# A change to a kernel

A Trainium2 kernel in raw Bass. Each change is traced through the code before it is run; then its result is given, and at the end why.

## The inputs

From the reference program:

~~~python
D_MODEL = 1024
BATCH = 1
SEQ = 256
DEPTH = 2
RMS_EPS = 1e-6
D_FF = 2816
SSD_WIDTH = D_MODEL
SSD_HEADDIM = 64
SSD_HEADS = SSD_WIDTH // SSD_HEADDIM
SSD_GROUPS = 2
SSD_HPG = SSD_HEADS // SSD_GROUPS
SSD_STATE = 128
SSD_CONV = 5
SSD_CHUNK = 128
SSD_XBC = SSD_WIDTH + 2 * SSD_GROUPS * SSD_STATE
MLA_HEADS = 8
MLA_Q_LORA = D_MODEL // 4
MLA_KV_LORA = D_MODEL // 8
MLA_NOPE = 64
MLA_ROPE = 32
MLA_QK = MLA_NOPE + MLA_ROPE
MLA_V = 64
MLA_WIDTH = MLA_HEADS * MLA_V
ROPE_BASE = 10000.0
ATTN_BLOCK = 128
CONV_WIDTH = D_MODEL // 2
CONV_GROUPS = 8
CONV_K = 3
D_MIX = SSD_WIDTH + MLA_WIDTH + CONV_WIDTH
IN_SIZES = (SSD_WIDTH, SSD_XBC, 2 * SSD_HEADS, MLA_Q_LORA, MLA_KV_LORA, MLA_ROPE, CONV_WIDTH, CONV_WIDTH, CONV_WIDTH)
D_IN = SSD_WIDTH + SSD_XBC + 2 * SSD_HEADS + MLA_Q_LORA + MLA_KV_LORA + MLA_ROPE + 3 * CONV_WIDTH
A_HEADS = 8
A_HEAD_DIM = 64
A_V_DIM = 2 * A_HEAD_DIM
A_WIDTH = A_HEADS * A_V_DIM
B_HEADS = 8
B_QK_DIM = 64
B_V_DIM = 128
CHUNK = 64
def setup_inputs(seed=0):
    out = dict(first_inputs(seed))
    for name, value in second_inputs(seed + 1).items():
        if name != "x":
            out[name + "_2"] = value
    return out
def setup_inputs(seed=0):
    import zlib
    import numpy as np
    out = dict(_drawn_inputs(seed))
    spreads = {}
    factors = {'mla_q_head_norm': 2.903,
     'norm_g_2': 7.29,
     'q_norm_g_2': 8.0,
     'k_norm_g_2': 8.0,
     'lambda_qk_2': 4.959,
     'attn_norm_g_2': 8.0,
     'conv_b_2': 31.373,
     'igate_b_2': 64.0,
     'mlstm_norm_g_2': 8.0}
    for name, (base, spread) in spreads.items():
        noise = np.random.default_rng([zlib.crc32(name.encode()), seed]).standard_normal(out[name].shape)
        drawn = base * np.exp(spread * noise) if base else spread * noise
        out[name] = __import__('jax').numpy.asarray(drawn.astype(out[name].dtype))
    for name, factor in factors.items():
        out[name] = (out[name] * factor).astype(out[name].dtype)
    return out
~~~

## The kernel

This version passes the check below. Parts that the changes do not touch are left out, as marked.

~~~python
from contextlib import ExitStack
import concourse.bass as bass
import numpy as np
from concourse import mybir
F32 = mybir.dt.float32
F32R = mybir.dt.float32r
I32 = mybir.dt.int32
ALU = mybir.AluOpType
ACT = mybir.ActivationFunctionType
AX = mybir.AxisListType
D = 1024
S = 256
# ... lines 13 to 17 left out
BLK = 1024
HALF = 3.1415925
STAGES = [("ffn", 0, 1), ("mix", 0), ("ffn", 0, 2), ("ffn", 1, 1), ("mix", 1), ("ffn", 1, 2),
          ("hyb", 0), ("hyb", 1)]
LAST = len(STAGES)
# ... lines 23 to 34 left out
    at, out = 0, {}
# ... lines 36 to 50 left out
    mk = np.concatenate([le, np.ones((128, 128), np.float32), le], 1) / np.float32(8)
# ... lines 52 to 67 left out
class Signals:
# ... lines 69 to 78 left out
        for key in keys:
# ... lines 80 to 82 left out
    def up(self, name, *keys):
        return self._step(name, 1, keys)
    def landed(self, name, *keys):
        return self._step(name, 16, keys)
    def at(self, name, key):
        if self.known:
            return self.sem(name), self.value[name, key]
        return self.sem(name), 1
# ... lines 91 to 98 left out
    def wait_ge(self, sem, value):
        if self.met.get(id(sem), 0) < value:
            self.eng.wait_ge(sem, value)
            self.met[id(sem)] = value
# ... lines 103 to 105 left out
    def then_inc(self, sem, n):
        return self
    def wait_ge(self, sem, value):
        return self
# ... lines 110 to 114 left out
    def __init__(self, key, name, l, ks, step, c0, w, kind, src, pairs=None, after=()):
        self.key, self.name, self.l, self.c0, self.w = key, name, l, c0, w
        self.kind, self.src, self.pairs, self.after = kind, src, pairs, after
        self.parts = [ks[at:at + step] for at in range(0, len(ks), step)]
        self.pair = None
# ... lines 120 to 145 left out
TABLE = {
    "decay0": "exp", "decay3": "log", "ex": "exp", "sc": "exp", "seg": "exp", "cn_a": "sqrt", "conv_silu": "silu",
# ... lines 148 to 151 left out
NEVER = 1 << 60
TAKES = {name: 1 for name in ("flip_x flip_lat flip_mo flip_ys flip_hb flip_oa flip_h flip_u rows cn_a cn_b qkt sc pt cum ex xs btk "
# ... lines 154 to 156 left out
LEAD = {
    "ffn": {},
    "mix": {"qk": 300, "mla_head": 60, "rope1": 300, "decay": -50, "states": 60, "segment": 30, "finish": 100, "flips": 30, "conv": 60, "conv2": 100, "evicted": 60},
    "hyb": {"hq": -200, "diff_head": 150, "sums": -100, "chain": 200, "hb_t": 30, "u": -200, "rows": -50, "hb": 200, "pair": 200, "hconv": -200, "bz": 30, "evicted": -50},
}
RULE = {"ffn": (400, 30, 60), "mix": (440, 100, 60), "hyb": (420, 30, 0)}
def plain(phase):
    if phase[0] == "flip":
# ... lines 165 to 173 left out
class Order:
    def __init__(self, stages):
        self.phases, self.blocks, self.lins = [], [], {}
        self.pairs, self.held, self.freed = [(0, 1), (2, 3), (4, 5)], [], {}
        self.stages, self.chains = stages, []
        self.at = {e: 0 for e in "PAVG"}
        self.ends, self.split_ends, self.owed, self.table = {}, {j: 0 for j in range(NSPLIT)}, [], None
        self.small, self.taken, self.empty = (6, 7), 0, {}
# ... lines 182 to 188 stand in the diff
        for c in (4, 6):
            self.add("flip", "x", 0, c, 2)
        self.add("split", 2)
        for n in range(2):
# ... lines 193 to 196 left out
        self.go(self.steps([("evict", ("up", 0, 1)), [("setup2",)], *([("rope", x)] for x in range(5))]))
        for i, st in enumerate(stages):
# ... lines 199 to 205 left out
        while self.turn(NEVER):
            pass
        assert not self.chains
        self.add("end")
    def add(self, *phase, since=0):
        self.phases.append(phase)
        name = plain(phase)
        if TABLE.get(name, self.table) != self.table:
            self.table = TABLE[name]
            self.at["A"] += 130
        if name == "tbanks":
            self.small = phase[1]
        since = max(since, self.room(name))
        first = 0
        for step in WORK.get(name, "").split():
            self.at[step[0]] = max(since, self.at[step[0]]) + int(step[1:])
            since = self.at[step[0]] + HOP[step[0]]
            if step[0] == "A":
                first = first or since
        for b in self.next_small(name):
            self.empty[b] = first if name == "seg" else since
        self.taken += TAKES.get(name, 0)
        self.ends[phase] = since
        if phase[0] == "evict":
            self.held.remove(self.lins[phase[1]].pair)
            self.freed[self.lins[phase[1]].pair] = since
        return since
# ... lines 233 to 274 left out
    def turn(self, limit):
        best, when, first = None, NEVER, NEVER
        for c in list(self.chains):
# ... lines 278 to 280 left out
            elif c.group is not None:
                s = max(c.ready, self.at[self.engine(c)], self.room(plain(c.group[0])))
                if s - c.lead < first:
                    best, when, first = c, s, s - c.lead
# ... lines 285 to 330 left out
    def block(self, lin, when):
# ... lines 332 to 379 left out
    tails = {i: {"ffn": "down", "mix": "wout", "hyb": "wo"}[st[0]] for i, st in enumerate(STAGES)}
# ... lines 381 to 400 left out
    def mix(self, i, l):
# ... lines 402 to 404 left out
        def lin(name, c0, w=512, kind="tok", more=(), after=(), pairs=None):
# ... lines 406 to 408 left out
        def rows():
# ... lines 410 to 554 left out
    def hyb(self, i, l):
        self.banks([(4, 5), (6, 7)], (0, 1, 2, 3))
        self.add("hyb_load", i)
        def lin(name, c0, n=(), kind="tok", w=512, step=2, after=()):
# ... lines 559 to 561 left out
        def rows():
# ... lines 563 to 579 left out
        def pair(p):
# ... lines 581 to 681 left out
class Kernel:
    def __init__(self, nc, ctx, io, order):
        self.nc, self.ctx, self.io = nc, ctx, io
        self.sig = Signals(nc, ctx)
        self.order = order
        self.blocks, self.lins = order.blocks, order.lins
        self.w_at, at = [], 0
        for lin, kk, _, _ in self.blocks:
            self.w_at.append(at)
            at += 128 * len(kk) * lin.w
        self.bank, self.stats, self.stat_at = {}, {}, {}
# ... lines 693 to 700 left out
    def arena(self, name, shape, at, dt=F32, base=None):
# ... lines 702 to 707 left out
    def allocate(self):
        self.top = (self.nc.sbuf_base + 31) // 32 * 32
        self.X = self.fixed("X", [128, 2, D])
        self.xn_at = self.top
# ... lines 712 to 716 left out
        self.RAW = self.fixed("RAW", [128, NRAW, BLK])
# ... lines 718 to 737 left out
        self.PS = [self.ctx.enter_context(self.nc.psum_tensor(f"bank{i}", [128, 512], F32)) for i in range(8)]
        mk = lambda n, s, a, dt=F32, base=None: self.arena(n, s, a, dt, base)
# ... lines 740 to 742 left out
        self.QTQ, _ = mk("QTQ", [96, 8, S], 0)
        self.QTK, _ = mk("QTK", [96, 8, S], 16384)
# ... lines 745 to 752 left out
        self.QKX, _ = mk("QKX", [128, 3104], m)
# ... lines 754 to 756 left out
        self.LN, _ = mk("LN", [128, 2, 2, 128], m)
# ... lines 758 to 764 left out
        self.RS, _ = mk("RS", [128, S], m)
# ... lines 766 to 773 left out
        self.SQ1, _ = mk("SQ1", [128, 1536], 8192)
# ... lines 775 to 778 left out
        self.ET, _ = mk("ET", [128, 4, 512], 32768)
# ... lines 780 to 785 left out
        self.YT, _ = mk("YT", [128, 2, D], 0, base=self.xn_at)
# ... lines 787 to 790 left out
        self.IFT, _ = mk("IFT", [16, S], x)
        self.PT2, h = mk("PT2", [128, 2, 384], h)
        self.T2, _ = mk("T2", [128, 2, 2, 2, 64], h)
# ... lines 794 to 799 left out
        self.VA, _ = mk("VA", [128, 2, D], h)
        self.BX, h = mk("BX", [128, 8, 260], h)
        self.HTB, _ = mk("HTB", [128, 4096], h, F32R)
        self.BC, h = mk("BC", [128, 8, S], h)
        self.VB, h = mk("VB", [128, 2, 8, 130], h)
        self.GB, _ = mk("GB", [128, 2, D], h)
# ... lines 806 to 808 left out
        self.BO, h = mk("BO", [128, 2, D], h)
        self.GA, _ = mk("GA", [128, 2, D], h)
        self.BZ, h = mk("BZ", [128, 2, D], h)
        self.SQB, _ = mk("SQB", [128, 2, D], h)
        self.E2, h = mk("E2", [128, 3, 384], h)
# ... lines 814 to 819 stand in the diff
    def row(self, name, l, n):
        at = ROW_AT[name, l]
        return self.ROW[:, at:at + n]
    def squares(self, t):
# ... lines 824 to 826 left out
        key = (kind, key[0], *key[2:])
        if key not in self.stats:
# ... lines 829 to 836 left out
    def split_of(self, j):
        lin, kk = self.blocks[j][:2]
        size = len(kk) * lin.w
        return self.RAW[:, j % NRAW, 0:size], self.WH[:, j % NSPLIT, 0:size], self.WL[:, j % NRAW, 0:size]
# ... lines 841 to 853 left out
    def gain(self, src, i, c):
        l = self.layer(i) if i < LAST else 0
# ... lines 856 to 869 left out
    def rows_of(self, src, c):
# ... lines 871 to 875 left out
        else:
            of = {"x": self.X, "mo": self.MO, "ys": self.XS, "hb": self.BO, "oa": self.QH, "u": self.GA}[src]
# ... lines 878 to 881 left out
    def x_added(self, i, n, t):
        if i == 0:
            return self.sig.at(f"x_in{n}{t}", 0)
        return self.sig.at("dve_out", ((self.order.tails[i - 1], i - 1, n), t))
BY_ACT = {"gate", "sm", "z", "uq", "ukv", "if", "bv", "aqk", "va", "bo", "ga", "az", "bz", "gb"}
class PE:
    def __init__(self, k, e):
        self.k, self.e, self.w = k, e, Waits(e)
        self.up, self.at, self.now = k.sig.up, k.sig.at, k.sig.now
        self.tset, self.nt = (6, 7), 0
# ... lines 892 to 899 stand in the diff
        }
        for name, *a in self.k.order.phases:
            if name in do:
                do[name](*a)
    def tbanks(self, banks):
# ... lines 905 to 911 left out
        self.k.bank[key] = b
        self.bank_free(b)
        self.emptied[b] = (name, event)
        return b, self.k.PS[b]
    def tr(self, out, in_, rows=128):
        return self.e.transpose(out, in_, self.k.EYE[0:rows, 0:rows])
# ... lines 918 to 926 stand in the diff
        _, hi, lo = k.split_of(j)
# ... lines 928 to 943 stand in the diff
                                      last and n == len(kk) - 1)
            m.then_inc(*self.up("block", j))
        if last:
# ... lines 947 to 952 stand in the diff
            name = "ys" if c < 8 else "mo" if c < 12 else "cn"
        self.w.wait_ge(*self.at("left", (name, src[1], c)))
    def products(self, lin, half, xh, xl, hi, lo, st, en):
        ps = self.k.PS[lin.pair[half]]
        if st:
            self.bank_free(lin.pair[half])
        if lin.kind == "tok":
            o, s = ps[:, 0:lin.w], slice(128 * half, 128 * half + 128)
            self.mm(o, xh[:, s], hi, st, False)
            self.mm(o, xl[:, s], hi, False, False)
            return self.mm(o, xh[:, s], lo, False, en)
        if lin.kind == "thin":
            o = ps[0:16, 0:256]
            self.mm(o, hi, xh, st, False)
            self.mm(o, hi, xl, False, False)
            return self.mm(o, lo, xh, False, en)
        for f in range(2):
            o, fs = ps[:, 256 * f:256 * f + 256], slice(256 * half + 128 * f, 256 * half + 128 * f + 128)
            self.mm(o, hi[:, fs], xh, st and f == 0, False)
            self.mm(o, hi[:, fs], xl, False, False)
            m = self.mm(o, lo[:, fs], xh, False, en)
        return m
    def flip(self, src, i, c0, n):
# ... lines 976 to 981 stand in the diff
            elif src == "h":
                w.wait_ge(*self.at("dve_out", (("up", i, c0 // 4), t)))
            elif src == "lat":
                w.wait_ge(*self.at("lat_act", (i, t, "y")))
# ... lines 986 to 995 left out
        for c in range(n):
            for t in range(2):
                m = self.tr(ps[:, 256 * c + 128 * t:256 * c + 128 * t + 128], rows[c][t])
        m.then_inc(*self.up("flip", (src, i, c0)))
    def rows(self, i):
        k, w = self.k, self.w
        dst = k.RBC if STAGES[i][0] == "mix" else k.RBC2
        b, ps = self.tbank(("rows", i), "rows_act", i)
        w.wait_ge(*self.at("const6", 0))
        w.wait_ge(*self.at("rows_dve", i))
        for t in range(2):
            m = self.mm(ps[:, 128 * t:128 * t + 128], k.ONE, dst[:, 1, 128 * t:128 * t + 128], t == 0, True)
        m.then_inc(*self.up("rows_pe", i))
    def cn_a(self, i):
# ... lines 1010 to 1013 left out
        for c in range(4):
            m = self.mm(ps[32 * c:32 * c + 32, 0:256], k.BLK64[:, 0:128:4], k.CH[:, c, :], True, True)
        m.then_inc(*self.up("cn_pe", (i, "var")))
    def cn_b(self, i, c):
# ... lines 1018 to 1020 left out
        self.mm(ps[:, 0:256], k.SPREAD[32 * c:32 * c + 32, :], k.RS[32 * c:32 * c + 32, :], True, True).then_inc(
            *self.up("cn_pe", (i, c)))
    def qkt(self, i, g):
# ... lines 1024 to 1032 left out
    def sc(self, i, h):
# ... lines 1034 to 1039 left out
    def pt(self, i, h):
# ... lines 1041 to 1047 left out
    def pv(self, i, h):
# ... lines 1049 to 1060 left out
    def cum(self, i):
# ... lines 1062 to 1106 left out
    def state(self, i, d, g):
# ... lines 1108 to 1111 left out
        self.mm(ps[:, :], k.BTK[:, d, 128 * g:128 * g + 128], k.XDD[:, 512 * g:512 * g + 512], True, True).then_inc(
            *self.up("state_pe", (i, d, g)))
    def fin(self, i, t, g):
# ... lines 1115 to 1117 left out
        self.mm(ps[:, :], k.XC[:, 10 + g, 128 * t:128 * t + 128], k.STT[:, g, :], True, True).then_inc(
# ... lines 1119 to 1122 left out
        b, bank = self.tbank(("seg", i, n), "et_act", (i, n))
# ... lines 1124 to 1180 left out
    def msc(self, i, p):
# ... lines 1182 to 1185 left out
        for st, (at, t0, wd) in enumerate(((0, 0, 256), (256, 128, 128))):
            for x in range(2):
                rows = slice(64 * x, 64 * x + 64)
# ... lines 1189 to 1192 left out
    def mse(self, i, h):
# ... lines 1194 to 1203 left out
        self.mm(ps[:, 256:384], k.LB[:, 128:256], frm.to_broadcast([128, 128]), False, True).then_inc(*self.up("mse_pe", (i, h)))
# ... lines 1205 to 1222 left out
        for c0, c1, q0, k1 in ((0, 128, 0, 128), (128, 384, 128, 256)):
# ... lines 1224 to 1236 left out
    def av(self, i, h):
# ... lines 1238 to 1241 left out
        for t in range(2):
            for kt in range(t + 1):
                m = self.mm(ps[:, 128 * t:128 * t + 128], k.PT2[:, h % 2, 128 * (t + kt):128 * (t + kt) + 128],
                            k.VA[:, kt, 128 * h:128 * h + 128], t == 0 and kt == 0, kt == t)
        m.then_inc(*self.up("av_pe", (i, h)))
class Scalar:
    def __init__(self, k, e):
        self.k, self.e, self.w = k, e, Waits(e)
        self.up, self.at, self.now = k.sig.up, k.sig.at, k.sig.now
    def program(self):
        do = {
            "setup": self.setup, "setup2": self.setup2, "split": self.split, "flip": self.flip, "rows": self.rows,
            "evict": self.evict, "xsq": self.xsq, "rope": self.rope, "conv": self.conv, "conv2": self.conv2, "conv_silu": self.conv_silu,
            "decay": self.decay, "lat_sq": self.lat_sq, "lat_y": self.lat_y, "cn_sq": self.cn_sq, "cn_a": self.cn_a,
            "cn_split": self.cn_split, "qk_sq": self.qk_sq, "qkt": self.qkt, "sc": self.sc, "pt": self.pt, "mo_sq": self.mo_sq, "cum": self.cum,
# ... lines 1257 to 1261 left out
        for name, *a in self.k.order.phases:
            if name in do:
                do[name](*a)
    def act(self, out, in_, func, **k):
        return self.e.activation(out, in_, func, **k)
    def setup(self):
        k = self.k
        self.e.dma_start(k.EYE, k.io["CST"][:, 0:128]).then_inc(*k.sig.landed("const0", 0))
        self.e.dma_start(k.COL[:, :], k.io["COLP"]).then_inc(*k.sig.landed("const1", 0))
# ... lines 1271 to 1273 left out
    def setup2(self):
        self.w.wait_ge(*self.at("const2", 0))
    def split(self, j):
        k, w = self.k, self.w
# ... lines 1278 to 1283 stand in the diff
        self.act(hi, raw, ACT.Copy).then_inc(*self.up("hi", j))
    def flip(self, src, i, c0, n):
        k, w = self.k, self.w
        ps = k.PS[k.bank["flip", src, i, c0]]
        hi, _ = k.left("y" if src in ("mo", "ys") else src)
        w.wait_ge(*self.at("flip", (src, i, c0)))
        if src in ("h", "u"):
            m = self.act(hi[:, c0:c0 + n, :].rearrange("p c s -> p (c s)"), ps[:, 0:256 * n], ACT.Copy)
        else:
            for c in range(n):
                m = self.act(hi[:, c0 + c, :], ps[:, 256 * c:256 * c + 256], ACT.Copy, scale=k.gain(src, i, c0 + c))
        m.then_inc(*self.up("left_hi", (src, i, c0)))
    def rows(self, i):
# ... lines 1297 to 1299 left out
        self.act(dst[:, 0, :], k.PS[k.bank["rows", i]][:, 0:256], ACT.Copy).then_inc(*self.up("rows_act", i))
        w.wait_ge(*self.now("rows_act"))
        self.act(dst[:, 1, :], dst[:, 0, :], ACT.Square).then_inc(*self.up("rows_act", (i, "sq")))
    def xsq(self, i, n):
        k, w = self.k, self.w
        for t in range(2):
# ... lines 1306 to 1308 left out
            self.act(k.JUNK[:, :], k.X[:, t, 512 * n:512 * n + 512], ACT.Square,
# ... lines 1310 to 1317 left out
    def evict(self, key):
        k, w = self.k, self.w
        if key[0] not in BY_ACT:
            return
        name, i = key[0], key[1]
        lin = k.lins[key]
        made = [self.at("half", key), self.at("block", lin.blocks[-1])] if name != "if" else []
        if name == "if":
            w.wait_ge(*self.at("block", lin.blocks[-1]))
            self.act(k.IFT[:, :], k.PS[lin.pair[0]][0:16, 0:256], ACT.Copy).then_inc(*self.up("act_out", (key, 0), (key, 1)))
# ... lines 1328 to 1330 left out
        for t in range(2):
            ps = k.PS[lin.pair[t]][:, 0:lin.w]
            r = k.rstd(i, t)
            w.wait_ge(*made[t])
            if name == "gate":
                j = key[2]
                if j >= 2:
                    w.wait_ge(*self.at("dve_out", (("up", i, j - 2), t)))
# ... lines 1339 to 1373 left out
    def conv(self, i, g, c):
        k, w, l = self.k, self.w, self.k.layer(i)
        ch = 4 * g + c
        w.wait_ge(*self.at("dve_out", (("xbc", i, g), c // 2)))
        self.act(k.XC[:, ch, :], k.XBG[:, g % 2, c, 0:256], ACT.Identity, scale=k.col("ssd_conv_w", l, ch),
                 bias=k.col("ssd_conv_b", l, ch)).then_inc(*self.up("conv_tap", (i, g, c)))
    def conv2(self, i, c):
        k, w, l = self.k, self.w, self.k.layer(i)
        w.wait_ge(*self.at("dve_out", (("pr", i), c // 2)))
        self.act(k.CW[:, c, :], k.PR[:, c, 0:256], ACT.Copy, scale=k.col("conv_w", l, c)).then_inc(*self.up("conv_tap", (i, c)))
# ... lines 1384 to 1406 left out
    def lat_y(self, i, t):
# ... lines 1408 to 1412 left out
        self.act(k.MP[:, t, 1, 0:128], k.SM[:, t, 288:416], ACT.Copy, scale=s2).then_inc(*self.up("lat_act", (i, t, "y")))
    def cn_sq(self, i):
        k, w = self.k, self.w
        for h in range(2):
            w.wait_ge(*self.at("dve_out", (("yc", i), h)))
        self.act(k.CH[:, :, :], k.CW[:, :, :], ACT.Square).then_inc(*self.up("cn_act", (i, "sq")))
    def cn_a(self, i):
        k, w = self.k, self.w
        w.wait_ge(*self.at("cn_pe", (i, "var")))
        self.act(k.RS[:, :], k.PS[k.bank["cn", i]][:, 0:256], ACT.Copy, scale=1.0 / 64, bias=EPS).then_inc(
# ... lines 1423 to 1425 left out
    def cn_split(self, i, c):
        k, w = self.k, self.w
        hi, _ = k.left("y")
        w.wait_ge(*self.at("cn_dve", (i, c)))
        self.act(hi[:, 12 + c, :], k.CW[:, c, :], ACT.Copy, scale=k.col("conv_out_norm", k.layer(i), c)).then_inc(
# ... lines 1431 to 1433 left out
        for key in ((("uq", i, 0), t), (("uq", i, 1), t), (("ukv", i, 0), t), (("ukv", i, 1), t)):
# ... lines 1435 to 1437 left out
    def qkt(self, i, g):
# ... lines 1439 to 1443 left out
        self.act(o, k.PS[k.bank["qkt", i, g]][0:96, :], ACT.Copy, scale=scale).then_inc(*self.up("qkt_act", (i, g)))
    def sc(self, i, h):
# ... lines 1446 to 1454 left out
    def pt(self, i, h):
# ... lines 1456 to 1459 left out
        self.act(k.MPT[:, h % 2, :, :].rearrange("p a s -> p (a s)"), k.PS[k.bank["pt", i, h]][:, :], ACT.Copy).then_inc(*self.up("pt_act", (i, h)))
    def mo_sq(self, i, t):
        k, w = self.k, self.w
        w.wait_ge(*self.at("mo_dve", (i, "half", 1)))
        self.act(k.MOQ[:, t, :], k.MO[:, t, :], ACT.Square).then_inc(*self.up("mo_act", (i, t)))
    def cum(self, i):
# ... lines 1466 to 1471 left out
        self.act(k.LBH[:, :], ps[:, :], ACT.Copy).then_inc(*self.up("cum_act", i))
# ... lines 1473 to 1476 left out
    def xs(self, i, t, c):
        k, w = self.k, self.w
        w.wait_ge(*self.at("xs_pe", (i, t, c)))
        self.act(k.XS[:, t, 128 * c:128 * c + 512], k.PS[k.bank["xs", i, t, c]][:, :], ACT.Copy).then_inc(
            *self.up("xs_act", (i, t, c)))
    def btk(self, i):
        k, w = self.k, self.w
        w.wait_ge(*self.at("btk_pe", i))
        self.act(k.BTK[:, :, :].rearrange("p t n -> p (t n)"), k.PS[k.bank["btk", i]][:, :], ACT.Copy).then_inc(
            *self.up("btk_act", i))
    def cbm(self, i):
        k, w = self.k, self.w
        w.wait_ge(*self.at("cbm_pe", i))
        self.act(k.CB[:, :, :, :].rearrange("p t g s -> p (t g s)"), k.PS[k.bank["cbm", i]][:, :], ACT.Copy).then_inc(
            *self.up("cbm_act", i))
    def state(self, i, d, g):
# ... lines 1493 to 1496 left out
        self.act(k.STT[:, g, :], k.PS[k.bank["state", i, d, g]][:, :], ACT.Copy).then_inc(*self.up("state_act", (i, d, g)))
# ... lines 1498 to 1510 left out
    def fin_norm(self, i, t, g):
# ... lines 1512 to 1514 left out
        self.act(xs, xs, ACT.Copy, scale=st).then_inc(*self.up("fin_act", (i, t, g, "y")))
    def hconv(self, i, c):
        k, w, l = self.k, self.w, self.k.layer(i)
        w.wait_ge(*self.at("dve_out", (("bqk", i, c // 4), c % 4 // 2)))
# ... lines 1519 to 1525 left out
    def chain(self, i, x):
# ... lines 1527 to 1530 left out
        elif x == 6:
            w.wait_ge(*self.at("chain_dve", (i, "mt")))
            self.act(k.LB[:, :], k.G2[:, 3, :], ACT.Copy).then_inc(*self.up("chain_act", (i, 6)))
# ... lines 1534 to 1551 left out
    def qkf(self, i, j, c):
        k, w = self.k, self.w
        w.wait_ge(*self.at("qkf_pe", (i, j, c)))
        self.act(k.QT2[:, 8 * j + c:8 * j + c + 2, :].rearrange("p a s -> p (a s)"), k.PS[k.bank["qkf", i, j, c]][:, :],
                 ACT.Copy).then_inc(*self.up("qkf_act", (i, j, c)))
# ... lines 1557 to 1562 left out
    def mn(self, i, h):
        k, w = self.k, self.w
        w.wait_ge(*self.at("mn_pe", (i, h)))
        self.act(k.HB[:, :, h, 0:129], k.PS[k.bank["mn", i, h]][:, 0:260].rearrange("p (t x) -> p t x", t=2)[:, :, 0:129],
                 ACT.Copy).then_inc(*self.up("mn_act", (i, h)))
# ... lines 1568 to 1574 left out
    def as_(self, i, h):
# ... lines 1576 to 1582 left out
        for r in range(2):
            for t, c0, c1 in ((0, 0, 128), (1, 128, 384)):
                at = 4 * h + 2 * t + r
                m = self.act(k.PA[:, h % 2, r, c0:c1], k.PS[k.bank["as", i, h, r]][:, c0:c1], ACT.Exp, bias=mx[:, 2 * r + t:2 * r + t + 1],
                             scale=scq[:, 8 * t + g + r:8 * t + g + r + 1], accum_out=sm[:, at:at + 1])
            m.then_inc(*self.up("as_act", (i, h, r)))
    def at_(self, i, h):
# ... lines 1590 to 1593 left out
        self.act(k.PT2[:, h % 2, :], k.PS[k.bank["at", i, h]][:, 0:384], ACT.Copy).then_inc(*self.up("at_act", (i, h)))
    def av(self, i, h):
# ... lines 1596 to 1598 left out
        self.act(k.QH[:, :, 128 * h:128 * h + 128], k.PS[k.bank["av", i, h]][:, 0:256].rearrange("p (t x) -> p t x", t=2), ACT.Copy).then_inc(
# ... lines 1600 to 1607 left out
class Vector:
    def __init__(self, k, e):
        self.k, self.e, self.w = k, e, Waits(e)
        self.up, self.at, self.now = k.sig.up, k.sig.at, k.sig.now
    def program(self):
        do = {
            "setup": self.setup, "setup2": self.setup2, "split": self.split, "flip": self.flip, "rows_x": self.rows_x,
            "evict": self.evict, "rstd": self.rstd, "rope": self.rope, "conv": self.conv, "conv2": self.conv2,
            "decay": self.decay, "lat_var": self.lat_var, "cn_a": self.cn_a, "cn_b": self.cn_b, "cn_split": self.cn_split,
            "qk_sum": self.qk_sum, "qk_norm": self.qk_norm, "rope1": self.rope1, "qk_rope": self.qk_rope, "sc": self.sc,
            "mo_a": self.mo_a, "mo_var": self.mo_var, "mo_y": self.mo_y, "cum": self.cum,
# ... lines 1619 to 1621 left out
            "hb_den": self.hb_den, "hb_sum": self.hb_sum, "hb_norm": self.hb_norm, "hb_y": self.hb_y, "bz_mul": self.bz_mul,
            "as": self.as_, "ap": self.ap, "oan_var": self.oan_var, "oan_y": self.oan_y,
        }
        for name, *a in self.k.order.phases:
# ... lines 1626 to 1631 stand in the diff
    def setup2(self):
        k = self.k
        for c in (2, 3, 6):
            self.w.wait_ge(*self.at(f"const{c}", 0))
        for l in range(L):
            g = k.col("mla_k_head_norm", l)
            self.e.tensor_tensor(g[0:64, :], g[0:64, :], k.col("mla_q_head_norm", l)[0:64, :], ALU.mult)
            self.e.memset(g[64:128, :], 1.0).then_inc(*self.up("gain_dve", l))
    def split(self, j):
        k, w = self.k, self.w
# ... lines 1642 to 1647 stand in the diff
        k, w, e = self.k, self.w, self.e
        ps = k.PS[k.bank["flip", src, i, c0]]
        hi, lo = k.left("y" if src in ("mo", "ys") else src)
        w.wait_ge(*self.at("left_hi", (src, i, c0)))
        keys = [(src, i, c) for c in range(c0, c0 + n)]
        if src in ("h", "u"):
            m = e.tensor_tensor(lo[:, c0:c0 + n, :].rearrange("p c s -> p (c s)"), ps[:, 0:256 * n],
                                hi[:, c0:c0 + n, :].rearrange("p c s -> p (c s)").bitcast(F32), ALU.subtract)
        else:
            for c in range(n):
                m = e.scalar_tensor_tensor(lo[:, c0 + c, :], ps[:, 256 * c:256 * c + 256], k.gain(src, i, c0 + c),
                                           hi[:, c0 + c, :].bitcast(F32), ALU.mult, ALU.subtract)
# ... lines 1660 to 1674 left out
    def rope(self, x):
        k, w, e = self.k, self.w, self.e
        T = k.XN
        ang, kk, r = T[:, 0, 0:96], T[:, 0, 128:224], T[:, 0, 256:352]
        two_pi = 2 * np.pi
        parts, rest = [], two_pi
        for bits in (5, 13, 21):
            c = float(np.floor(rest * 2.0 ** bits) / 2.0 ** bits)
            parts.append(c)
# ... lines 1684 to 1689 stand in the diff
                e.tensor_scalar(T[:, 0, 48 * t:48 * t + 16], k.INV[:, 0:16], k.ST[:, t:t + 1], None, ALU.mult)
                e.tensor_scalar(T[:, 0, 48 * t + 16:48 * t + 48], k.INV[:, 16:48], k.ST[:, 2 + t:3 + t], None,
                                ALU.mult).then_inc(*self.up("rope_dve"))
            w.wait_ge(*self.now("rope_dve"))
            return
        shift = np.pi / 2 if x < 3 else 0.0
        if x in (1, 3):
            if x == 3:
                w.wait_ge(*self.at("rope_act", 2))
            e.tensor_scalar(kk, ang, 1 / two_pi, shift / two_pi, ALU.mult, ALU.add).then_inc(*self.up("rope_dve"))
            w.wait_ge(*self.now("rope_dve"))
            e.tensor_scalar(kk, kk, 12582912.0, -12582912.0, ALU.add, ALU.add).then_inc(*self.up("rope_dve"))
            w.wait_ge(*self.now("rope_dve"))
            e.scalar_tensor_tensor(r, kk, -parts[0], ang, ALU.mult, ALU.add).then_inc(*self.up("rope_dve"))
            for c in parts[1:]:
                w.wait_ge(*self.now("rope_dve"))
                e.scalar_tensor_tensor(r, kk, -c, r, ALU.mult, ALU.add).then_inc(*self.up("rope_dve"))
# ... lines 1707 to 1711 left out
    def evict(self, key):
        k, w, e = self.k, self.w, self.e
        name, i = key[0], key[1]
        lin = k.lins[key]
        if name in BY_ACT:
            return
        made = [self.at("half", key), self.at("block", lin.blocks[-1])]
        l = k.layer(i)
# ... lines 1720 to 1727 stand in the diff
            j = key[2]
            if j >= 2:
                w.wait_ge(*self.at("flip", ("h", i, 4 * j - 6)))
            for t in range(2):
                w.wait_ge(*made[t])
                w.wait_ge(*self.at("act_out", (("gate", i, j), t)))
                e.scalar_tensor_tensor(k.H[:, j % 2, t, 0:lin.w], k.PS[lin.pair[t]][:, 0:lin.w], k.rstd(i, t),
                                       k.SG[:, j % 2, t, 0:lin.w], ALU.mult, ALU.mult).then_inc(*self.up("dve_out", (key, t)))
        elif name in ("wb", "wa"):
            n = key[2]
            for t in range(2):
                w.wait_ge(*made[t])
                p = k.PS[lin.pair[t]][:, :]
                b = k.GB[:, t, 512 * n:512 * n + 512]
                if name == "wb":
                    w.wait_ge(*self.at("act_out", (("gb", i, n), t)))
                    e.tensor_tensor(b, b, p, ALU.mult).then_inc(*self.up("dve_out", (key, t)))
                    continue
                a = k.GA[:, t, 512 * n:512 * n + 512]
                w.wait_ge(*self.at("act_out", (("ga", i, n), t)))
                e.tensor_tensor(a, a, p, ALU.mult).then_inc(*self.up("dve_out", (key, t)))
                w.wait_ge(*self.at("dve_out", (("wb", i, n), t)))
                w.wait_ge(*self.now("dve_out"))
                e.tensor_tensor(a, a, b, ALU.add).then_inc(*self.up("u_dve", (i, n, t)))
        else:
# ... lines 1753 to 1755 left out
            for h in range(2):
                w.wait_ge(*made[h])
                p = k.PS[lin.pair[h]][:, :]
# ... lines 1759 to 1767 left out
                elif name == "pr":
                    w.wait_ge(*self.at("dve_out", (("ch", i), h)))
# ... lines 1770 to 1777 left out
                m.then_inc(*self.up("dve_out", (key, h)))
    def conv(self, i, g, c):
# ... lines 1780 to 1782 left out
        w.wait_ge(*self.at("dve_out", (("xbc", i, g), c // 2)))
# ... lines 1784 to 1788 left out
    def conv2(self, i, c):
        k, w, e, l = self.k, self.w, self.e, self.k.layer(i)
        o = k.CW[:, c, :]
        w.wait_ge(*self.at("dve_out", (("pr", i), c // 2)))
# ... lines 1793 to 1857 left out
    def cn_a(self, i):
# ... lines 1859 to 1861 left out
    def cn_b(self, i, c):
# ... lines 1863 to 1865 left out
    def cn_split(self, i, c):
        k, w, e = self.k, self.w, self.e
        hi, lo = k.left("y")
        w.wait_ge(*self.at("cn_act", (i, "hi", c)))
        w.wait_ge(*self.at("flip", ("mo", i, 10)))
        e.scalar_tensor_tensor(lo[:, 12 + c, :], k.CW[:, c, :], k.col("conv_out_norm", k.layer(i), c),
                               hi[:, 12 + c, :].bitcast(F32), ALU.mult, ALU.subtract).then_inc(*self.up("left", ("cn", i, 12 + c)))
# ... lines 1873 to 1883 left out
    def qk_sum(self, i, t):
# ... lines 1885 to 1887 left out
        e.tensor_reduce(st, k.squares(t).rearrange("p (n w) -> p n w", n=16), AX.X, ALU.add).then_inc(*self.up("qk_dve"))
# ... lines 1889 to 1909 left out
    def qk_rope(self, i, t):
        k, w, e = self.k, self.w, self.e
        x1, x2 = (k.QK[:, t, :, at:at + 16].rearrange("p (j h) x -> p j h x", j=2) for at in (64, 80))
        c1, s2, s1, c2 = (k.T1[:, a, t, :, :].unsqueeze(2).to_broadcast([128, 2, 8, 16]) for a in range(4))
# ... lines 1914 to 1923 left out
    def sc(self, i, h):
# ... lines 1925 to 1927 left out
        e.tensor_reduce(mx, k.PS[k.bank["sc", i, h]][:, :].rearrange("p (t k) -> p t k", t=2), AX.X, ALU.max).then_inc(*self.up("sc_dve"))
# ... lines 1929 to 1931 left out
    def mo_a(self, i, half):
        k, w, e = self.k, self.w, self.e
        sums = k.stat(("scs", i), 16).rearrange("p (t h) -> p t h", t=2)[:, :, 4 * half:4 * half + 4]
        w.wait_ge(*self.at("sc_act", (i, 4 * half + 3)))
        e.reciprocal(sums, sums).then_inc(*self.up("mo_dve"))
        w.wait_ge(*self.now("mo_dve"))
        w.wait_ge(*self.at("pv_pe", (i, 4 * half + 3)))
        e.tensor_tensor(k.MO[:, :, 256 * half:256 * half + 256].rearrange("p t (h x) -> p t h x", h=4),
                        k.PS[2][:, :].rearrange("p (t h x) -> p t h x", t=2, h=4),
                        sums.unsqueeze(3).to_broadcast([128, 2, 4, 64]), ALU.mult).then_inc(*self.up("mo_dve", (i, "half", half)))
    def mo_var(self, i, t):
# ... lines 1943 to 1945 left out
        e.tensor_reduce(st, k.MOQ[:, t, :].rearrange("p (n w) -> p n w", n=8), AX.X, ALU.add).then_inc(*self.up("mo_dve"))
# ... lines 1947 to 1954 left out
    def cum(self, i):
# ... lines 1956 to 1959 left out
        e.tensor_tensor(k.LBH[96:128, :], ps[96:128, :], k.LBH[96:128, :].bitcast(F32), ALU.subtract).then_inc(*self.up("cum_dve", i))
    def state_x(self, i, d):
        k, w, e = self.k, self.w, self.e
        at = 64 * d + 32 * d + 16
# ... lines 1964 to 1975 left out
        at = 64 * t + 32 * (1 - t)
# ... lines 1977 to 1984 left out
        both = k.ET[:, n % 4, 0:256]
# ... lines 1986 to 2011 left out
    def hconv(self, i, c):
        k, w, e, l = self.k, self.w, self.e, self.k.layer(i)
        w.wait_ge(*self.at("dve_out", (("bqk", i, c // 4), c % 4 // 2)))
# ... lines 2015 to 2036 left out
    def chain(self, i, x):
        k, w, e = self.k, self.w, self.e
        SP, IF, G2 = k.SP2, k.IF, k.G2
        up, now = self.up, self.now
# ... lines 2041 to 2053 left out
        elif x == 4:
# ... lines 2055 to 2059 left out
            e.tensor_tensor(G2[:, 3, :], ps[:, 0:256], G2[:, 2, :], ALU.subtract).then_inc(*up("chain_dve", (i, "g3")))
# ... lines 2061 to 2066 left out
        elif x == 6:
            w.wait_ge(*self.at("chain_act", (i, 6)))
            e.tensor_tensor(k.LB[32:64, :], G2[32:64, 3, :], k.LB[32:64, :].bitcast(F32), ALU.subtract)
            e.tensor_tensor(k.LB[96:128, :], G2[96:128, 3, :], k.LB[96:128, :].bitcast(F32), ALU.subtract).then_inc(
                *up("chain_dve", (i, "lb")))
    def lam(self, i, x):
# ... lines 2073 to 2075 left out
        if x == 0:
# ... lines 2077 to 2081 left out
            e.tensor_reduce(lam[:, 0:2], tmp.rearrange("p (a b) -> p a b", a=2), AX.X, ALU.add).then_inc(*self.up("lam_dve", (i, 0)))
        else:
            w.wait_ge(*self.at("lam_act", i))
            e.tensor_tensor(lam[:, 2:3], lam[:, 1:2], lam[:, 0:1], ALU.subtract).then_inc(*self.up("lam_dve"))
            w.wait_ge(*self.now("lam_dve"))
            e.tensor_scalar(k.SS[:, 70 + l:71 + l], lam[:, 2:3], -lam_init, None, ALU.add).then_inc(*self.up("lam_dve", (i, 1)))
    def rope2(self, i):
# ... lines 2089 to 2092 left out
        for j in range(2):
            g = k.row(("q_norm_g_2", "k_norm_g_2")[j], l, 64)
            half = lambda x: g[:, 32 * x:32 * x + 32].unsqueeze(1).to_broadcast([128, 2, 32])
# ... lines 2096 to 2100 left out
    def hq_sum(self, i, j, n):
# ... lines 2102 to 2104 left out
        e.tensor_reduce(st, k.SQ[:, n, :].rearrange("p (n w) -> p n w", n=16), AX.X, ALU.add).then_inc(*self.up("hq_dve"))
# ... lines 2106 to 2145 left out
        up, now = self.up, self.now
# ... lines 2147 to 2153 left out
    def hb_sum(self, i, t):
# ... lines 2155 to 2157 left out
        e.tensor_reduce(st, k.SQB[:, t, :].rearrange("p (h x) -> p h x", h=8), AX.X, ALU.add).then_inc(*self.up("hb_dve", (i, t, "sum")))
# ... lines 2159 to 2209 left out
        for t, c0, c1 in ((0, 0, 128), (1, 128, 384)):
# ... lines 2211 to 2239 left out
class Pool:
    def __init__(self, k, e):
        self.k, self.e, self.w = k, e, Waits(e)
        self.up, self.at, self.now = k.sig.up, k.sig.at, k.sig.now
# ... lines 2244 to 2253 left out
    def setup(self):
# ... lines 2255 to 2258 left out
        self.e.dma_start(k.POS[:, :], k.io["POSITIONS"]).then_inc(*k.sig.landed("const3", 0))
        self.e.dma_start(k.C[:, 128:NCONST], k.io["CST"][:, 128:NCONST]).then_inc(*k.sig.landed("const6", 0))
        self.e.dma_start(k.ROW[:, :], k.io["ROWP"]).then_inc(*k.sig.landed("const2", 0))
        self.e.dma_start(k.SPREAD[:, :], k.io["CSTG"]).then_inc(*k.sig.landed("const4", 0))
        self.e.dma_start(k.R[:, :], k.io["CSTR"]).then_inc(*k.sig.landed("const5", 0))
        self.w.wait_ge(*self.at("halves", 0))
    def setup2(self):
# ... lines 2266 to 2275 left out
    def mix_pads(self, i):
        k, w, e = self.k, self.w, self.e
        w.wait_ge(*self.at("block", k.last_block(k.order.tails[i - 1], i - 1, 1)))
# ... lines 2279 to 2319 left out
    def hyb_load(self, i):
        k, w, e = self.k, self.w, self.e
        w.wait_ge(*self.at("block", k.last_block(k.order.tails[i - 1], i - 1, 1)))
# ... lines 2323 to 2332 left out
class Sync:
    def __init__(self, k, e):
        self.k, self.e, self.w = k, e, Waits(e)
        self.up, self.at, self.now = k.sig.up, k.sig.at, k.sig.now
    def program(self):
        k, w, e = self.k, self.w, self.e
        for n in range(2):
# ... lines 2340 to 2359 stand in the diff
    io["out"] = nc.dram_tensor("out_0_dram", (1, S, D), F32, kind="ExternalOutput").ap()
    return io
def build_program(nc, io, order):
    with ExitStack() as ctx:
        k = Kernel(nc, ctx, io, order)
        for engine in (PE, Scalar, Vector, Pool, Sync):
            engine(k, Dry()).program()
        k.sig.restart()
        with nc.Block() as block:
            block.tensor(lambda e: PE(k, e).program())
            block.vector(lambda e: Vector(k, e).program())
            block.scalar(lambda e: Scalar(k, e).program())
            block.gpsimd(lambda e: Pool(k, e).program())
            block.sync(lambda e: Sync(k, e).program())
def pack_small(inputs):
# ... lines 2375 to 2379 left out
    rows = []
    for name, n in ROWS:
        for l in range(L):
            rows.append(np.broadcast_to(inputs[name][l].reshape(1, n), (128, n)))
    c, g, r = constants()
    return {"COLP": np.ascontiguousarray(np.concatenate(cols, 1)),
            "ROWP": np.ascontiguousarray(np.concatenate(rows, 1)), "CST": c,
# ... lines 2387 to 2389 left out
def pack_weights(inputs, blocks):
    parts = []
    for lin, kk, _, _ in blocks:
        k0, nk = kk[0], len(kk)
# ... lines 2394 to 2398 left out
def kernel(**inputs):
# ... lines 2400 to 2404 left out
    order = Order(STAGES)
    arrays["WALL"] = pack_weights(inputs, order.blocks)
    io = dram(nc, arrays)
# ... lines 2408 to 2410 left out
~~~

## The check

Each version is built for the chip and then run in the instruction-level simulator with its race detector on. The run must end, and the outputs must be finite and agree with the reference within bounds. A version can fail by a data race, a semaphore race, a deadlock, NaN or inf, wrong values, a read of memory that it has not written, or a refusal by the build. The simulator fills memory that was never written with NaN and refuses most reads of bytes that still belong to an earlier tile. The race detector takes semaphore waits and drains, with what follows from them, as order. Queue order serves between TensorE's matmuls and transposes, except in the row-tile case below; on another engine it does not order a compute instruction's write after an earlier compute instruction's read, whatever the distance. It also counts as data races, when nothing orders them, two engines on one PSUM bank and 32-partition quadrant, reads included; two matmuls from different row tiles of one tiling mode into one bank and quadrant; and two Pool instructions in which different Q7 cores both read or both write the same 16 partitions, the cores being counted from each operand's start partition. A wait on an engine's compute instruction covers its earlier compute instructions. Most reads of SBUF or PSUM bytes last written under another tensor's name are refused, padding included.

## Change 1, to the kernel above

~~~diff
--- before.py
+++ after.py
@@ -182,7 +182,9 @@
         self.rule("ffn")
         self.add("setup")
         self.add("tbanks", (4, 5, 6, 7))
+        self.add("warm", 0, 4)
         self.add("flip", "x", 0, 0, 2)
+        self.add("warm", 1, 3)
         self.add("split", 0)
         self.add("flip", "x", 0, 2, 2)
         self.add("split", 1)
@@ -814,6 +816,8 @@
         self.G2, h = mk("G2", [128, 5, S], h)
         self.SQ, _ = mk("SQ", [128, 2, D], 0, base=self.xn_at)
         self.POS, _ = mk("POS", [128, 4], 6016, I32, base=self.xn_at)
+        self.BLANK, _ = mk("BLANK", [128, 256], 0, base=self.xn_at)
+        self.final = (self.order.tails[LAST - 1], LAST - 1, 1)
     def col(self, name, l, i=0, n=1):
         at = COL_AT[name, l] + i
         return self.COL[:, at:at + n]
@@ -892,8 +896,8 @@
         self.emptied = {}
     def program(self):
         do = {
-            "setup": self.setup, "setup2": self.setup2, "tbanks": self.tbanks, "block": self.block, "flip": self.flip, "rows": self.rows,
-            "qkt": self.qkt, "sc": self.sc, "pt": self.pt, "pv": self.pv, "cn_a": self.cn_a, "cn_b": self.cn_b, "cum": self.cum,
+            "setup": self.setup, "setup2": self.setup2, "warm": self.warm, "tbanks": self.tbanks, "block": self.block, "flip": self.flip,
+            "rows": self.rows, "qkt": self.qkt, "sc": self.sc, "pt": self.pt, "pv": self.pv, "cn_a": self.cn_a, "cn_b": self.cn_b, "cum": self.cum,
             "ex": self.ex, "xs": self.xs, "btk": self.btk, "cbm": self.cbm, "state": self.state, "fin": self.fin,
             "seg": self.seg, "apply": self.apply, "ift": self.ift, "chain": self.chain, "qkf": self.qkf,
             "msc": self.msc, "mse": self.mse, "mn": self.mn, "as": self.as_, "at": self.at_, "av": self.av,
@@ -918,9 +922,15 @@
     def mm(self, out, lhs, rhs, start, stop):
         return self.e.matmul(out, lhs, rhs, start=start, stop=stop, skip_group_check=True)
     def setup(self):
-        self.w.wait_ge(*self.at("const0", 0))
+        pass
     def setup2(self):
         pass
+    def warm(self, x, n):
+        k, w = self.k, self.w
+        w.wait_ge(*self.at("blank", 0))
+        for _ in range(n):
+            m = self.mm(k.PS[3][:, 0:256], k.BLANK[:, 0:128], k.BLANK[:, 0:256], True, True)
+        m.then_inc(*self.up("warm_pe", x))
     def block(self, j):
         k, w = self.k, self.w
         lin, kk, first, last = k.blocks[j]
@@ -928,16 +938,24 @@
         hi = hi.rearrange("p (k n) -> p k n", k=len(kk))
         lo = lo.rearrange("p (k n) -> p k n", k=len(kk))
         xh, xl = k.left(lin.src[0])
-        w.wait_ge(*self.at("lo", j))
+        w.wait_ge(*(self.at("lo", j) if j else self.at("lo_first", 0)))
         if last and lin.kind != "thin":
             for c in kk:
                 self.left_made(lin.src, c)
             for half in range(2):
+                if half and lin.key == k.final:
+                    for q in range(2):
+                        for n, c in enumerate(kk):
+                            m = self.quarter(lin, q, xh[:, c, 128:256], xl[:, c, 128:256], hi[:, n, :], lo[:, n, :])
+                        m.then_inc(*(self.up("block", j) if q else self.up("tail_pe", 0)))
+                    continue
                 for n, c in enumerate(kk):
                     m = self.products(lin, half, xh[:, c, :], xl[:, c, :], hi[:, n, :], lo[:, n, :], first and n == 0, n == len(kk) - 1)
                 m.then_inc(*(self.up("block", j) if half else self.up("half", lin.key)))
         else:
             for n, c in enumerate(kk):
+                if n and not j:
+                    w.wait_ge(*self.at("lo", 0))
                 self.left_made(lin.src, c)
                 for half in range(1 if lin.kind == "thin" else 2):
                     m = self.products(lin, half, xh[:, c, :], xl[:, c, :], hi[:, n, :], lo[:, n, :], first and n == 0,
@@ -947,6 +965,12 @@
             by = "act_out" if lin.key[0] in BY_ACT else "dve_out"
             for t in range(2):
                 self.emptied[lin.pair[t]] = (by, (lin.key, t))
+    def quarter(self, lin, q, xh, xl, hi, lo):
+        at = slice(256 * q, 256 * q + 256)
+        o = self.k.PS[lin.pair[1]][:, at]
+        self.mm(o, xh, hi[:, at], False, False)
+        self.mm(o, xl, hi[:, at], False, False)
+        return self.mm(o, xh, lo[:, at], False, True)
     def left_made(self, src, c):
         name = src[0]
         if name == "y":
@@ -976,6 +1000,7 @@
         k, w = self.k, self.w
         rows = [k.rows_of(src, c) for c in range(c0, c0 + n)]
         b, ps = self.tbank(("flip", src, i, c0), "left", (src, i, c0))
+        w.wait_ge(*self.at("const0", 0))
         for t in range(2):
             if src == "x":
                 w.wait_ge(*k.x_added(i, c0 // 4, t))
@@ -1278,6 +1303,12 @@
         if j >= len(k.blocks):
             return
         raw, hi, _ = k.split_of(j)
+        if j == 0:
+            w.wait_ge(*self.at("raw_first", 0))
+            self.act(hi[:, 0:512], raw[:, 0:512], ACT.Copy).then_inc(*self.up("hi_first", 0))
+            w.wait_ge(*self.at("raw0", 0))
+            self.act(hi[:, 512:1024], raw[:, 512:1024], ACT.Copy).then_inc(*self.up("hi", 0))
+            return
         w.wait_ge(*self.at(f"raw{j % NRAW}", j))
         if j >= NSPLIT:
             w.wait_ge(*self.at("block", j - NSPLIT))
@@ -1626,6 +1657,7 @@
             if name in do:
                 do[name](*a)
     def setup(self):
+        self.e.memset(self.k.BLANK[:, :], 0.0).then_inc(*self.up("blank", 0))
         self.e.memset(self.k.HM[:, :], -0.5).then_inc(*self.up("halves", 0))
         self.w.wait_ge(*self.at("const0", 0))
         self.w.wait_ge(*self.at("const1", 0))
@@ -1642,6 +1674,12 @@
         if j >= len(k.blocks):
             return
         raw, hi, lo = k.split_of(j)
+        if j == 0:
+            w.wait_ge(*self.at("hi_first", 0))
+            self.e.tensor_tensor(lo[:, 0:512], raw[:, 0:512], hi[:, 0:512].bitcast(F32), ALU.subtract).then_inc(*self.up("lo_first", 0))
+            w.wait_ge(*self.at("hi", 0))
+            self.e.tensor_tensor(lo[:, 512:1024], raw[:, 512:1024], hi[:, 512:1024].bitcast(F32), ALU.subtract).then_inc(*self.up("lo", 0))
+            return
         w.wait_ge(*self.at("hi", j))
         self.e.tensor_tensor(lo, raw, hi.bitcast(F32), ALU.subtract).then_inc(*self.up("lo", j))
     def flip(self, src, i, c0, n):
@@ -1684,6 +1722,7 @@
             rest -= c
         parts.append(float(rest))
         if x == 0:
+            w.wait_ge(*self.at("warm_pe", 1))
             e.tensor_copy(k.ST[:, 0:4], k.POS[:, :]).then_inc(*self.up("rope_dve"))
             w.wait_ge(*self.now("rope_dve"))
             for t in range(2):
@@ -1720,8 +1759,16 @@
         if name in ("down", "wout", "wo"):
             n = key[2]
             for t in range(2):
+                x = k.X[:, t, 512 * n:512 * n + 512]
+                if t and key == k.final:
+                    w.wait_ge(*self.at("tail_pe", 0))
+                    e.scalar_tensor_tensor(x[:, 0:256], k.PS[lin.pair[1]][:, 0:256], 1.0, x[:, 0:256], ALU.mult, ALU.add).then_inc(
+                        *self.up("tail_dve", 0))
+                    w.wait_ge(*made[1])
+                    e.scalar_tensor_tensor(x[:, 256:512], k.PS[lin.pair[1]][:, 256:512], 1.0, x[:, 256:512], ALU.mult, ALU.add).then_inc(
+                        *self.up("dve_out", (key, 1)))
+                    continue
                 w.wait_ge(*made[t])
-                x = k.X[:, t, 512 * n:512 * n + 512]
                 e.scalar_tensor_tensor(x, k.PS[lin.pair[t]][:, :], 0.5 if name == "down" else 1.0, x, ALU.mult, ALU.add).then_inc(
                     *self.up("dve_out", (key, t)))
         elif name == "up":
@@ -2340,20 +2387,27 @@
             for t in range(2):
                 e.dma_start(k.X[:, t, 512 * n:512 * n + 512], k.io["x"][0, 128 * t:128 * t + 128, 512 * n:512 * n + 512]).then_inc(
                     *k.sig.landed(f"x_in{n}{t}", 0))
+            if n == 0:
+                first = k.io["WALL"][0:128 * BLK].rearrange("(p n) -> p n", p=128)
+                e.dma_start(k.RAW[:, 0, 0:512], first[:, 0:512]).then_inc(*k.sig.landed("raw_first", 0))
+                e.dma_start(k.RAW[:, 0, 512:1024], first[:, 512:1024]).then_inc(*k.sig.landed("raw0", 0))
         for j, (lin, kk, _, _) in enumerate(k.blocks):
             at, size = k.w_at[j], len(kk) * lin.w
+            if j == 0:
+                continue
             if j >= NRAW:
                 w.wait_ge(*self.at("block", j - NRAW))
             e.dma_start(k.RAW[:, j % NRAW, 0:size], k.io["WALL"][at:at + 128 * size].rearrange("(p n) -> p n", p=128)).then_inc(
                 *k.sig.landed(f"raw{j % NRAW}", j))
-        for n in range(2):
-            for t in range(2):
+        for n, t, c0, c1 in ((0, 0, 0, 512), (0, 1, 0, 512), (1, 0, 0, 512), (1, 1, 0, 256), (1, 1, 256, 512)):
+            if c1 == 256:
+                w.wait_ge(*self.at("tail_dve", 0))
+            else:
                 w.wait_ge(*k.x_added(LAST, n, t))
-                e.dma_start(k.io["out"][0, 128 * t:128 * t + 128, 512 * n:512 * n + 512], k.X[:, t, 512 * n:512 * n + 512]).then_inc(
-                    *k.sig.landed(f"out{n}{t}", 0))
-        for n in range(2):
-            for t in range(2):
-                w.wait_ge(*self.at(f"out{n}{t}", 0))
+            e.dma_start(k.io["out"][0, 128 * t:128 * t + 128, 512 * n + c0:512 * n + c1],
+                        k.X[:, t, 512 * n + c0:512 * n + c1]).then_inc(*k.sig.landed(f"out{n}{t}{c0}", 0))
+        for name in ("out000", "out010", "out100", "out110", "out11256"):
+            w.wait_ge(*self.at(name, 0))
 def dram(nc, arrays):
     io = {n: nc.dram_tensor(f"in_{n}_dram", a.shape, mybir.dt.from_np(a.dtype), kind="ExternalInput").ap()
           for n, a in arrays.items()}
~~~

### Trace

1. Hunks in order.
 - Order: adds phases `("warm",0,4)` before the first flip and `("warm",1,3)` after it.
 - Kernel: `BLANK` [128,256] F32 at `xn_at`, bytes 0 to 1023; `final` = ("wo", 7, 1), since `LAST` is 8 and stage 7 is "hyb".
 - PE dispatch: adds "warm".
 - PE `setup`: drops the const0 wait. `warm` writes PS[3][:, 0:256] and increments `warm_pe`.
 - PE `block`: block 0 waits `lo_first`, then `lo` before n = 1; the final lin's last block runs half 1 as two column quarters, with `tail_pe` after the first.
 - `quarter`: three matmuls, 256 columns of PS[lin.pair[1]].
 - PE `flip`: const0 wait.
 - Scalar and Vector `split`: block 0 in two halves, `hi_first`/`hi`, `lo_first`/`lo`.
 - Vector `setup`: memset of BLANK, `blank`.
 - Vector `rope` x = 0: waits `warm_pe` key 1.
 - Vector `evict`: final key, t = 1, in two column halves, `tail_dve` then `dve_out`.
 - Sync: block 0 load in two DMAs (`raw_first`, `raw0`); output in five DMAs.

2. Warm phases in the scheduler. `WORK.get(name, "")`, `TAKES.get(name, 0)` and `TABLE.get` accept an unknown name. `plain`, `room` and `next_small` are not printed in full; "setup" passes through the same `add` without an entry in the printed tables. Only PE has "warm" in its `do`, and the others skip it by `if name in do`. No failure shows here.

3. BLANK contents. Vector writes all 256 columns, then increments `blank`; PE executes `w.wait_ge(*self.at("blank", 0))` before reading [:, 0:128] and [:, 0:256]. K = 128, M = 128, N = 256, fp32 output in 1 KiB of one bank: legal. POS starts at byte 6016, so its DMA does not overlap 0 to 1023.

4. Could XN be written over BLANK while PE reads? `rope` x = 0 writes T[:, 0, 0:96], bytes 0 to 383. It first waits `warm_pe` key 1: key 0 gives 1, key 1 gives 2, so it waits for 2, which covers all seven matmuls. Those matmuls waited for the memset, so write after write is ordered too. Later rope steps follow `rope_dve`. The placement of JUNK and of the left operands is not printed.

5. Bank 3. `tbanks` gives flips 4 to 7; pairs (0,1) and (2,3) belong to blocks. Both warm phases precede every block, and all their writers are TensorE instructions of one row tile, so queue order serves. The first product there has start True and overwrites. No other engine touches bank 3 before a block's signal.

6. EYE. PE's const0 wait moved from `setup` to `flip`, ahead of the transposes. The first flip precedes every other printed use of EYE on PE, and warm does not read it. The dropped wait is replaced.

7. Block 0. The load moves 128·1024 elements viewed as [128,1024]; columns 0:512 land under `raw_first` = 16 and 512:1024 under `raw0` = 16. Both `landed` calls give key 0, which Scalar's `at` calls look up. With w = 512 and two chunks, n = 0 reads hi and lo columns 0:512, n = 1 reads 512:1024. PE waits `lo_first` for n = 0; that subtraction waited `hi_first`, which waited the DMA. For n = 1 it waits `lo`, which follows `hi` and `raw0`. The block's width rests on unprinted lines, but BLK = 1024 and 512-wide gate evictions agree.

8. Slot reuse. Block NRAW reloads RAW slot 0 after `block` 0, which waited for `lo` 0, after both reads of RAW. Its `raw0` value becomes 32. Sync's loop `continue`s for j = 0, so there is no double load. This sequence is ordered.

9. Final quarters, values. The last block of wo has `first` False if the lin has several blocks; earlier blocks started PS[pair[1]] over 512 columns. q = 0 covers 0:256 and q = 1 covers 256:512, with rows 128:256 of the tokens: the same three products as `products`. `stop` True after each chunk has no effect on the written bits. The Trainium skill's PSUM page says the last flag behaves like 0. Sums are unchanged.

10. Final quarters, order between engines. PE issues:
 q = 0: matmuls to PS[pair[1]][:, 0:256], the last increments `tail_pe`;
 q = 1: matmuls to PS[pair[1]][:, 256:512], the last increments `block` j.
 Vector issues:
 `w.wait_ge(*self.at("tail_pe", 0))`, then `scalar_tensor_tensor` reading PS[pair[1]][:, 0:256], all 128 partitions.
 Is there something between PE's q = 1 and that read? PE has no wait after `tail_pe`; `quarter` contains none, and no `tail_dve` wait exists on PE. Vector's wait for `block` j (`made[1]`) stands after the first read.
 So q = 1 writes and Vector's read are unordered, in one 2 KiB bank (512 fp32) and in all four quadrants. Columns are disjoint, but the PSUM page of the Trainium skill says collisions are by bank and quadrant, disjoint columns included. The check counts exactly this pair.

11. Could timing separate them? Between a TensorE write and a VectorE read the detector takes only waits and drains, with what follows from them, as order. Moreover, q = 1 follows q = 0 at once with six 256-column fp32 matmuls if kk has two chunks, so overlap is also likely in time.

12. Compare half 0: Vector reads PS[pair[0]] after `half` while PE writes PS[pair[1]], a different bank. That older overlap is harmless; the new one splits one bank.

13. Outputs. Names are out000, out010, out100, out110 and out11256, matching the final waits. The 1,1,0:256 store waits `tail_dve`; the 256:512 store waits `dve_out` (final, 1). X columns are written by Vector before each store reads them. Nothing on PE waits for these, so no cycle arises.

14. Semaphores. Eight extra names appear: blank, warm_pe, lo_first, hi_first, raw_first, tail_pe, tail_dve and one more output. The prior total is not printed, so no refusal can be shown.

15. Weighing. The warm-up, first-block and store changes have closing waits. The `tail_pe` split leaves TensorE writes and a VectorE read on one bank and quadrant without order, on every schedule. The forecast is a data race reported at the final wo eviction.

Verdict before the run: it fails with a data race (chance of passing: 4 in 100).

### Result

The version failed with a data race.

~~~text
PsumBankConflict: PSUM bank conflict (core 0): DVE READ(bank5) and the earlier PE WRITE(bank5) both use PSUM bank 5, partitions 0-31, and nothing orders them: the earlier instruction is PE instruction #9465 and engine DVE is only synchronized with PE instructions through #9459.
Prior Instruction I-10993 :  PE Matmult out=[dt.float32@bank5_set+256:[[512, 128], [1, 256]]] in=[dt.float32r@WL_53_set+1792:[[8192, 128], [1, 256]], dt.float32r@FR_66_set+1920:[[11264, 128], [1, 128]]] start_tensor_calc=False stop_tensor_calc=True tile_size=(128, 128) tile_position=(0, 0)  update:S[block]++1
Current Instruction I-14619 : DVE TensorScalarPtr wait:S[tail_pe]>=1 out=[dt.float32@X_49_set+1536:[[2048, 128], [1, 256]]] in=[dt.float32@bank5_set:[[512, 128], [1, 256]], 1, dt.float32@X_49_set+1536:[[2048, 128], [1, 256]]] op0=AluOpType.mult reverse0=False op1=AluOpType.add reverse1=False apply_transpose=False is_tensor_scalar_addr=False is_scalar_tensor_tensor=True is_tensor_tensor_scan=False negate_second_output=False  update:S[tail_dve]++1
~~~

## Trying a fix

Step 10 found this fault. I-14619, DVE's read of `bank5` columns 0:256, waits `S[tail_pe]>=1`, which covers PE through #9459; I-10993, PE #9465, is the sixth matmul of q = 1 and writes `bank5_set+256`. A repair must put q = 1 in a separate bank to keep the overlap.

~~~diff
--- before.py
+++ after.py
@@ -945,7 +945,9 @@
             for half in range(2):
                 if half and lin.key == k.final:
+                    _, spare = self.tbank(("tail", 0), "dve_out", (lin.key, 1))
                     for q in range(2):
+                        o = spare[:, 0:256] if q else k.PS[lin.pair[1]][:, 0:256]
                         for n, c in enumerate(kk):
-                            m = self.quarter(lin, q, xh[:, c, 128:256], xl[:, c, 128:256], hi[:, n, :], lo[:, n, :])
+                            m = self.quarter(o, q, xh[:, c, 128:256], xl[:, c, 128:256], hi[:, n, :], lo[:, n, :], q == 1 and n == 0)
                         m.then_inc(*(self.up("block", j) if q else self.up("tail_pe", 0)))
                     continue
@@ -966,8 +968,7 @@
             for t in range(2):
                 self.emptied[lin.pair[t]] = (by, (lin.key, t))
-    def quarter(self, lin, q, xh, xl, hi, lo):
+    def quarter(self, o, q, xh, xl, hi, lo, st):
         at = slice(256 * q, 256 * q + 256)
-        o = self.k.PS[lin.pair[1]][:, at]
-        self.mm(o, xh, hi[:, at], False, False)
+        self.mm(o, xh, hi[:, at], st, False)
         self.mm(o, xl, hi[:, at], False, False)
         return self.mm(o, xh, lo[:, at], False, True)
@@ -1763,8 +1764,9 @@
                 if t and key == k.final:
                     w.wait_ge(*self.at("tail_pe", 0))
-                    e.scalar_tensor_tensor(x[:, 0:256], k.PS[lin.pair[1]][:, 0:256], 1.0, x[:, 0:256], ALU.mult, ALU.add).then_inc(
+                    e.scalar_tensor_tensor(x, k.PS[lin.pair[1]][:, :], 1.0, x, ALU.mult, ALU.add).then_inc(
                         *self.up("tail_dve", 0))
+                    w.wait_ge(*self.now("tail_dve"))
                     w.wait_ge(*made[1])
-                    e.scalar_tensor_tensor(x[:, 256:512], k.PS[lin.pair[1]][:, 256:512], 1.0, x[:, 256:512], ALU.mult, ALU.add).then_inc(
+                    e.scalar_tensor_tensor(x[:, 256:512], k.PS[k.bank["tail", 0]][:, 0:256], 1.0, x[:, 256:512], ALU.mult, ALU.add).then_inc(
                         *self.up("dve_out", (key, 1)))
                     continue
~~~

After `tail_pe`, PE writes only the spare bank, so Vector may read all of bank 5: columns 256:512 hold the earlier blocks' sums, and the last block's share is added after `block`. The wait on `tail_dve` orders the two updates of X. The risks are the left-out parts of `tbank` and `bank_free`, and a second fault behind the first. No flip should follow the last block, so the borrowed bank should close no cycle. Chance of passing: 85 in 100.

The patched version passed the check.

The run confirms that the warm-up, the split first block and the divided tail pass together; the patched version was not run on a chip. The patch cures the fault and keeps the overlap. "A repair must put q = 1 in a separate bank" is too strong as a reading of the bank rule: that rule goes by bank and quadrant, so it alone would also allow a division by token rows into different quadrants of one bank. The store that waits for `tail_dve` now follows a 512-column update, and columns 256:512 of X are updated twice. The left-out lines of `tbank`, and `bank_free`, were guessed at.

## Why change 1 failed

The deciding rule is in the check's text and in the Trainium skill's PSUM page: disjoint columns of one bank and quadrant still collide, so a signal for finished columns does not free the bank.

Before the change, `w.wait_ge(*made[t])` stood ahead of a single read of the whole bank, so all its writes ended first.

A chip would be harmed when the accesses overlap. The PSUM page reports status 1004 and mostly wrong data for colliding readers.

The trace in hindsight. Step 10 decided it, and step 12 named the contrast that holds: half 0 is read while TensorE writes a different bank.

Step 11 is false in "six 256-column fp32 matmuls": the message shows `float32r` operands. The count of six holds, which also settles its "if kk has two chunks".

Step 2 rested on left-out `plain`, `room` and `next_small`, step 4 on the unprinted places of JUNK and the left operands, step 5 on an assumed assignment of the early block pairs, and step 7 on the first block's width. The patched version keeps the warm-up and the split first block, so these doubts close for this check. The doubt of step 14 about the semaphore total closes because the failing version itself was built and ran as far as the race report.

Step 9 left open whether the final `wo` has several blocks. The patched version adds columns 256:512 of bank 5 without a write from the last block there, so its pass supports that earlier blocks wrote them.

To carry over. When a matmul output is evicted in column pieces to start earlier, check whether the remaining pieces lie in the same PSUM bank and quadrants. If TensorE still writes there, a semaphore for the finished columns does not make the read safe.
